# A change to a kernel

A Trainium2 kernel in raw Bass. Each change is traced through the code before it is run; then its result is given, and at the end why.

## The inputs

From the reference program:

~~~python
D_MODEL = 1024
BATCH = 1
SEQ = 512
DEPTH = 1
DEC_BATCH = 8
DEC_SEQ = 4
PAST_LEN = 1024
PAGE_SIZE = 128
GLA_HEADS = 4
GLA_DK = 64
GLA_DV = 128
GLA_GATE_RANK = 16
GLA_TAU = 16.0
GLA_CHUNK = 16
GLA_WIDTH = GLA_HEADS * GLA_DV
NSA_HEADS = 8
NSA_KV_GROUPS = 2
NSA_REP = NSA_HEADS // NSA_KV_GROUPS
NSA_DH = 64
NSA_WIDTH = NSA_HEADS * NSA_DH
KV_WIDTH = NSA_KV_GROUPS * NSA_DH
CMP_STRIDE = 16
CMP_LEN = 2 * CMP_STRIDE
SEL_BLOCK = 64
SEL_PER = SEL_BLOCK // CMP_STRIDE
SEL_TOP_N = 16
WINDOW = 512
Q_BLOCK = 64
D_FF = 2816
CONV_W = 3
RMS_EPS = 1e-6
BIG = 1e30
IN_SIZES = (GLA_HEADS * GLA_DK, GLA_HEADS * GLA_DK, GLA_WIDTH, GLA_GATE_RANK, GLA_WIDTH,
            NSA_WIDTH, KV_WIDTH, KV_WIDTH, KV_WIDTH, KV_WIDTH, KV_WIDTH, KV_WIDTH, 3 * NSA_HEADS)
D_IN = sum(IN_SIZES)
kernel_name = "hymba_gla_nsa_convffn_step"
~~~

The reference program's inputs, by name, type and shape:

~~~text
x_prompt: float32 [1, 512, 1024]
x_sample: float32 [8, 4, 1024]
cache_kv: float32 [1, 80, 128, 4, 2, 64]
cache_win: float32 [1, 8, 512, 2, 2, 64]
state_gla: float32 [1, 8, 4, 64, 128]
state_conv: float32 [1, 8, 2, 2816]
page_table: int32 [8, 8]
c_prompt: float32 [1, 1024]
c_sample: float32 [8, 1024]
norm1: float32 [1, 1024]
norm2: float32 [1, 1024]
w_ada: float32 [1, 1024, 6144]
b_ada: float32 [1, 6144]
w_in: float32 [1, 1024, 2856]
w_gla_a: float32 [1, 16, 256]
b_gla_a: float32 [1, 256]
gla_norm: float32 [1, 512]
q_norm: float32 [1, 64]
kc_norm: float32 [1, 64]
ks_norm: float32 [1, 64]
kw_norm: float32 [1, 64]
w_ck: float32 [1, 32, 64, 64]
w_cv: float32 [1, 32, 64, 64]
nsa_norm: float32 [1, 512]
w_out: float32 [1, 1024, 1024]
w_up: float32 [1, 1024, 2816]
w_gate: float32 [1, 1024, 2816]
conv_w: float32 [1, 3, 2816]
conv_b: float32 [1, 2816]
w_down: float32 [1, 2816, 1024]
~~~

## The kernel

This version passes the check below. Parts that the changes do not touch are left out, as marked.

~~~python
from contextlib import ExitStack
import numpy as np
import concourse.bass as bass
# ... lines 4 to 9 stand in the diff
P = 128
D = 1024
KD = D // P
SEQ = 512
NB = 8
TS = 4
NS = NB * TS
PAIRS = NB // 2
PR = 2 * 8 * TS
TOK = SEQ + NS
HALF = TOK // 2
QT = SEQ // P
TILES = QT + 1
ROWS = [P] * QT + [NS]
PAST = 1024
PAGES = PAST // P
H = 4
# ... lines 27 to 30 left out
G = 2
R = 4
# ... lines 33 to 39 left out
DF = 2816
FT = DF // P
# ... lines 42 to 46 left out
Z_GV, Z_Q, Z_KC, Z_VC, Z_KS, Z_VS, Z_KW, Z_VW, Z_NG = 0, 512, 1024, 1152, 1280, 1408, 1536, 1664, 1792
ZW = Z_NG + 3 * G * R
# ... lines 49 to 52 left out
SLOT = KD * 528
# ... lines 54 to 68 left out
UNITS = projection_units()
EARLY = 14
def constant_columns():
    at, cols = 0, {}
# ... lines 73 to 80 left out
def constants():
# ... lines 82 to 106 left out
    col = np.arange(NS)
# ... lines 108 to 120 left out
class Steps:
    def __init__(self, eng, sem):
        self.eng, self.sem, self.base, self.n, self.i, self.per = eng, sem, 0, 0, None, 0
    def mark(self, ins):
        ins.then_inc(self.sem, 1)
        self.n += 1
    def settle(self):
        at = self.base + self.n
        self.eng.wait_ge(self.sem, at if self.i is None else self.i * self.per + at)
    def link(self, ins):
        self.mark(ins)
        self.settle()
    def enter(self, i, per):
        self.base, self.n, self.i, self.per = self.base + self.n, 0, i, per
    def leave(self, turns):
        assert self.n == self.per, (self.n, self.per)
        self.base, self.n, self.i = self.base + turns * self.per, 0, None
def hybrid_layer(nc, A, out, cst):
    scr_gate = nc.dram_tensor("scr_gate", (2, G * R, TS, 3, PAIRS), F32, kind="Internal").ap()
    scr_o = nc.dram_tensor("scr_o", (NB, G, R, TS, DH), F32, kind="Internal").ap()
    with ExitStack() as ctx:
        def sb(name, shape, dt=F32):
            return ctx.enter_context(nc.sbuf_tensor(name, shape, dt))
        def sem(name):
            return ctx.enter_context(nc.semaphore(name))
        ctx.enter_context(nc.allow_non_contiguous_dma(reason="small gathers of gates and scalars"))
        twin = [ctx.enter_context(nc.psum_tensor(f"bank{n}", [P, 2, 512], F32)) for n in ("01", "23", "47", "56")]
# ... lines 148 to 160 stand in the diff
        conv = sb("conv", [P, FT, 20])
        cT = sb("cT", [P, KD * SEQS])
        sq = sb("sq", [P, TILES, 12])
        gates = sb("gates", [P, TILES, 24])
        qgain = sb("qgain", [P, 1])
# ... lines 166 to 172 stand in the diff
            for s in shape:
                n *= s
            v = room[0:rows, a:a + n]
            if len(shape) == 2:
                return v.rearrange("p (a b) -> p a b", b=shape[1])
            if len(shape) == 3:
                return v.rearrange("p (a b c) -> p a b c", b=shape[1], c=shape[2])
            return v
# ... lines 181 to 190 left out
        zf = z[:, :, :].rearrange("p a b -> p (a b)")
# ... lines 192 to 236 left out
        pc, pg, pb = [at(10688 + 64 * n, NCS, rows=PR) for n in range(3)]
        pb = pb[:, 0:14]
        peq = at(10832, 14, rows=PR)
        drop = at(10848, NSEL, rows=PR)
        dsm = at(10864, 20, rows=PR)
# ... lines 242 to 252 stand in the diff
        cols_t, cols_ok, cexp_ok, csil_ok, cT_t, cT_ok, conv_t, conv_ok = map(
            sem, ("cols_t", "cols_ok", "cexp_ok", "csil_ok", "cT_t", "cT_ok", "conv_t", "conv_ok"))
        ada_out, ada_row, ada_t, mod_ok = map(sem, ("ada_out", "ada_row", "ada_t", "mod_ok"))
        ssq_ok, rstd_ok, xn_ok, xn_t, feat_ok = map(sem, ("ssq_ok", "rstd_ok", "xn_ok", "xn_t", "feat_ok"))
        unit_out, unit_act, unit_dve, samp_out, samp_ok = map(
            sem, ("unit_out", "unit_act", "unit_dve", "samp_out", "samp_ok"))
        qsq_ok, qss_ok, qrs_ok, qn_ok, q_t, qT_ok, k_t, kT_ok, kv_ok = map(
            sem, ("qsq_ok", "qss_ok", "qrs_ok", "qn_ok", "q_t", "qT_ok", "k_t", "kT_ok", "kv_ok"))
        gexp_ok, gate_ok = map(sem, ("gexp_ok", "gate_ok"))
        la_out, la_ok, lal_ok, lag_ok, b_out, b_ok, dl_ok, ex_ok, glaq_ok = map(
            sem, ("la_out", "la_ok", "lal_ok", "lag_ok", "b_out", "b_ok", "dl_ok", "ex_ok", "glaq_ok"))
        dec_ok, keyc_ok, att_out, att_ok, o_out, o_ok = map(
# ... lines 265 to 271 stand in the diff
            sem, ("cs_out", "cs_ok", "ce_ok", "cp_ok", "cpt_out", "cpt_ok", "co_out", "co_ok"))
        qcur_ok, s_out, s_ok, e_ok, t_out, t_ok, pv_out, pv_ok = map(
            sem, ("qcur_ok", "s_out", "s_ok", "e_ok", "t_out", "t_ok", "pv_out", "pv_ok"))
        ld_k, ld_kw, v_free, passed = [sem("ld_k0"), sem("ld_k1")], sem("ld_kw"), sem("v_free"), sem("passed")
        ld_v, dt_out, dt_act, dq_ok, dn_ok = map(sem, ("ld_v", "dt_out", "dt_act", "dq_ok", "dn_ok"))
        da_pe, da_dve, da_act = map(sem, ("da_pe", "da_dve", "da_act"))
# ... lines 278 to 284 stand in the diff
        ut_t, ut_ok = sem("ut_t"), sem("ut_ok")
        dve_steps, act_steps, pool_steps = sem("dve_steps"), sem("act_steps"), sem("pool_steps")
        GD = 16
        ATT = [(g, br, t) for g in range(G) for br in range(2) for t in range(QT)]
        DONE = []
# ... lines 290 to 306 left out
        def unit_home(unit):
            kind, _, (name, j), _, width = unit
            if kind == "t":
                return z[0:ROWS[j], j, name:name + width]
            return {"gqk": gqk[:, j, 0:SEQ], "ga": gaT[:, 0:SEQ], "gr": gr[:, j, 0:SEQ]}[name]
        def piece_home(s, w):
            if w == 6:
                return dTw[:, s, :]
# ... lines 315 to 328 stand in the diff
            for name, first, n in (("norm1", 0, 8), ("norm2", 8, 8), ("b_ada", 16, 48), ("gla_norm", 66, 4)):
                sp.dma_start(rows[first:first + n, :],
                             A[name].rearrange("l (k p) -> (l k) p", p=P)).then_inc(ld_rows, 16)
            for name, row in (("kc_norm", 64), ("q_norm", 65)):
                for g in range(G):
                    sp.dma_start(rows[row:row + 1, g * DH:(g + 1) * DH], A[name]).then_inc(ld_rows, 16)
            nsa_rows = A["nsa_norm"].rearrange("l (g r d) -> (l r) g d", g=G, r=R)
            for g in range(G):
                sp.dma_start(rows[70:74, g * DH:(g + 1) * DH], nsa_rows[:, g, :]).then_inc(ld_rows, 16)
            w_ada = A["w_ada"].rearrange("l (k p) n -> (l p) k n", p=P)
            w_in = A["w_in"].rearrange("l (k p) n -> (l p) k n", p=P)
            for n, item in enumerate(STREAM):
# ... lines 341 to 346 left out
                if n == 6:
                    sp.wait_ge(xn_ok, TILES)
                    sp.dma_start(s0, A["state_gla"].rearrange("l b (p hh) d e -> (l hh d) b p e", p=2)).then_inc(ld_s0, 16)
                if n == 1:
                    sp.dma_start(x[:, 0:QT, :],
                                 A["x_prompt"].rearrange("b (t p) d -> (b p) t d", p=P)).then_inc(ld_x, 16)
                    sp.dma_start(x[0:NS, QT, :],
                                 A["x_sample"].rearrange("b t d -> (b t) d")).then_inc(ld_x, 16)
                if n == 3:
                    sp.dma_start(frows[0:16, :],
                                 A["state_conv"].rearrange("l b k f -> (l b k) f")).then_inc(ld_frows, 16)
                    sp.dma_start(frows[16:19, :], A["conv_w"][0]).then_inc(ld_frows, 16)
                    sp.dma_start(frows[19:20, :], A["conv_b"]).then_inc(ld_frows, 16)
                    sp.dma_start(wga[:, :], A["w_gla_a"][0]).then_inc(ld_small, 16)
                    sp.dma_start(bga[:, :], A["b_gla_a"]).then_inc(ld_small, 16)
                    for j, name in enumerate(("ks_norm", "kw_norm")):
                        sp.dma_start(kgain[:, j, :], A[name][0].partition_broadcast(P)).then_inc(ld_small, 16)
                    sp.dma_start(table[:, :],
                                 A["page_table"].rearrange("b n -> (b n)").unsqueeze(0)).then_inc(ld_small, 16)
# ... lines 366 to 368 left out
            for kv, name in enumerate(("w_ck", "w_cv")):
                for g in range(G):
                    sp.dma_start(wc[g * DH:(g + 1) * DH, kv, :, g * DH:(g + 1) * DH],
                                 A[name][0].rearrange("j d e -> d j e")).then_inc(ld_wc, 16)
# ... lines 373 to 375 left out
            sp.sem_inc(dt_out, 7)
# ... lines 377 to 381 left out
            def load_keys(i):
                for s in range(2):
                    for n, page in enumerate(page_numbers(i, s)):
                        if n % 4 == 0:
                            primed(sp, dt_out, i * 14 + (7 * s + 3 * (n // 4 + 1)))
                        sp.dma_start(kpage[:, n, :],
                                     cache[bass.ds(page, 1), :, 0:384].rearrange("a p c -> (a p) c")).then_inc(ld_k[n // 4], 16)
# ... lines 389 to 391 left out
            def load_values(i):
                for s in range(2):
# ... lines 394 to 396 left out
                    for n, page in enumerate(pages):
                        sp.dma_start(vpage[:, s, n * P:(n + 1) * P],
                                     cache[bass.ds(page, 1), :, 384:512].rearrange("a p c -> (a p) c")).then_inc(ld_v, 16)
                    sp.dma_start(vwin[:, s, :].rearrange("p (t c) -> p t c", c=P),
                                 window[bass.ds(i * 2 + s, 1)].rearrange(
# ... lines 402 to 404 left out
            with sp.Fori(0, PAIRS - 1) as i:
                load_keys(i + 1)
                load_values(i + 1)
            w_out = A["w_out"][0]
            sp.wait_ge(da_pe, 8 * (PAIRS - 1) + 3)
# ... lines 410 to 420 stand in the diff
                    for g in range(G):
# ... lines 422 to 444 stand in the diff
            for s in (ld_cond, ld_const, ld_consts):
                sp.wait_ge(s, 16)
        @block.gpsimd
        def _(pool):
            kv_p, kv_s, win_p, win_s = out[2], out[3], out[4], out[5]
            pool.dma_start(win_s[0, :, 0:WIN - TS].rearrange("b k a g d -> b (k a g d)"),
                           A["cache_win"][0, :, TS:WIN].rearrange("b k a g d -> b (k a g d)")).then_inc(st, 16)
            pool.wait_ge(ld_consts, 16)
            pool.wait_ge(o_ok, 2 * QT)
            for b in range(NB // 2):
                pool.tensor_scalar(vm[0][:, b, :], z[0:NS, QT, 0:H * DV], const("seqmask", NS)[:, b:b + 1], None,
# ... lines 456 to 473 left out
            pool.dma_start(kv_p[0, 0].rearrange("(t p) a g d -> p t (a g d)", p=P),
                           z[:, 0:QT, Z_KC:Z_KW]).then_inc(st, 16)
            pool.dma_start(kv_s[0].rearrange("b t a g d -> (b t) (a g d)"), z[0:NS, QT, Z_KC:Z_KW]).then_inc(st, 16)
            pool.dma_start(win_p[0, 0].rearrange("(t p) a g d -> p t (a g d)", p=P),
                           z[:, 0:QT, Z_KW:Z_NG]).then_inc(st, 16)
            for b in range(NB):
                pool.dma_start(win_s[0, b, WIN - TS:WIN].rearrange("t a g d -> t (a g d)"),
                               z[b * TS:(b + 1) * TS, QT, Z_KW:Z_NG]).then_inc(st, 16)
            pool.wait_ge(st_gate, 16 * NB)
            pool.wait_ge(st_gla, 32)
            pool.dma_start(gdec, scr_gate.rearrange("s h t j n -> (s h t) j n")).then_inc(st_o, 16)
            with pool.Fori(0, PAIRS) as i:
                primed(pool, da_dve, i * 10 + 10)
                for s in range(2):
                    for g in range(G):
# ... lines 489 to 504 stand in the diff
                return pe.transpose(dst, src, ident[0:n, 0:n])
            pe.wait_ge(ld_const, 16)
            pe.wait_ge(ld_rows, 16 * 10)
            flip(bank[0][:, 0:74], rows, 74).then_inc(cols_t, 1)
            pe.wait_ge(csil_ok, 1)
            flip(bank[1][:, 0:KD * SEQS], cexp, KD * SEQS).then_inc(cT_t, 1)
            def norm_transposes(turn):
                pe.wait_ge(xn_ok, TILES * (turn + 1))
                for k in range(KD):
                    if k >= 4:
                        pe.wait_ge(feat_ok, 10 * turn + k - 3)
# ... lines 516 to 539 left out
            def unit_product(u):
                kind, n, dst, c0, width = UNITS[u]
# ... lines 542 to 576 left out
            pe.wait_ge(feat_ok, 10)
# ... lines 578 to 585 left out
            for t in range(TILES):
                dst = bank[4 + t // 2][0:ROWS[t], (t % 2) * 256:(t % 2 + 1) * 256]
# ... lines 588 to 606 left out
            for step in range(2 * QT):
# ... lines 608 to 625 left out
                for hh in range(2):
                    part, head = slice(hh * DK, (hh + 1) * DK), 2 * p + hh
                    v = z[:, t, head * DV:(head + 1) * DV]
                    dst = bank[6 + hh][:, 0:P]
# ... lines 630 to 663 left out
            for half in range(2):
                pe.wait_ge(vm_ok, NB // 2 * (half + 1))
# ... lines 666 to 679 left out
            pe.wait_ge(qn_ok, TILES)
# ... lines 681 to 737 left out
            with pe.Fori(0, R) as i:
                def scores(u):
                    g, br, t = ATT[u]
                    primed(pe, s_ok, i * 16 + max(u - 3, 0))
                    pe.matmul(bank[u % 4][:, 0:(t + 1) * P], qcur[g * DH:(g + 1) * DH, t * P:(t + 1) * P],
                              kT[g * DH:(g + 1) * DH, 2 + br, 0:(t + 1) * P], start=True, stop=True).then_inc(s_out, 1)
# ... lines 744 to 772 left out
            def piece(i, v):
# ... lines 774 to 780 left out
                for q in range(4):
                    src = kwin[:, q, :] if w == 6 else kpage[:, (w // 3) * 4 + q, (w % 3) * P:(w % 3 + 1) * P]
                    last = flip(bank[v % 2][:, q * P:(q + 1) * P], src)
                last.then_inc(dt_out, 1)
            def sample_turn(i, following):
# ... lines 786 to 793 left out
                pe.sem_inc(passed, 1)
# ... lines 795 to 811 left out
                pe.sem_inc(passed, 1)
# ... lines 813 to 816 left out
                pe.sem_inc(passed, 1)
# ... lines 818 to 822 left out
                pe.matmul(bank[4][0:PR, 96:128], q, kT[:, 3, SEQ:TOK], start=True, stop=True).then_inc(da_pe, 1)
                pieces(2, 4)
                primed(pe, da_dve, i * 10 + 7)
                pe.sem_inc(passed, 1)
# ... lines 827 to 829 left out
                pe.sem_inc(passed, 1)
# ... lines 831 to 837 left out
                pe.sem_inc(passed, 1)
# ... lines 839 to 857 left out
            for k in range(KD):
                if k >= 7:
                    pe.wait_ge(mx_ok, k - 6)
                for t in range(QT):
                    last = flip(bank[k % 7][:, t * P:(t + 1) * P], z[:, t, k * P:(k + 1) * P])
                last.then_inc(mx_t, 1)
            pe.wait_ge(mx_dve, 2)
# ... lines 865 to 903 stand in the diff
            pe.wait_ge(gel_ok, FT)
            for f in range(FT):
                last = flip(bank[f // 4][0:18, (f % 4) * P:(f % 4 + 1) * P], utail[:, f, :])
# ... lines 907 to 913 stand in the diff
            steps = Steps(a, act_steps)
            def root(dst, src, scale):
                steps.link(a.activation(dst, src, ACT.Ln, bias=eps[0:src.shape[0]], scale=scale))
                return a.activation(dst, dst, ACT.Exp, scale=-0.5)
            a.wait_ge(ld_cond, 32)
            a.activation(cexp, cond, ACT.Exp, scale=-1.0).then_inc(cexp_ok, 1)
            a.wait_ge(ld_const, 16)
            def norm_roots(turn):
                for t in range(TILES):
                    m = ROWS[t]
                    steps.link(a.activation(junk[0:m], x[0:m, t, :], ACT.Square, accum_out=nss[0:m, t:t + 1]))
                root(nss[:, :], nss[:, :], 1.0 / D).then_inc(rstd_ok, 1)
# ... lines 926 to 928 left out
            def unit_out_of_bank(n):
                home = unit_home(UNITS[n])
                a.wait_ge(unit_out, n + 1)
                a.activation(home, unit_bank(n)[0:home.shape[0], 0:home.shape[-1]], ACT.Copy).then_inc(unit_act, 1)
# ... lines 933 to 978 left out
            a.wait_ge(qss_ok, TILES)
            root(sq[:, :, :], sq[:, :, :], 1.0 / DH).then_inc(qrs_ok, 1)
            a.activation(gates[:, 0:QT, :], z[:, 0:QT, Z_NG:ZW], ACT.Exp, scale=-1.0)
            a.activation(gates[0:NS, QT, :], z[0:NS, QT, Z_NG:ZW], ACT.Exp, scale=-1.0).then_inc(gexp_ok, 1)
            for r in range(R):
                a.wait_ge(q_t, r + 1)
                a.activation(qT[:, r, 0:SEQ], bank[4 + r][:, :], ACT.Copy, scale=qgain[:, 0:1]).then_inc(qT_ok, 1)
# ... lines 986 to 988 left out
            a.activation(silu, gr[:, :, :], ACT.Exp, scale=-1.0).then_inc(mx_act, 1)
# ... lines 990 to 997 left out
            a.wait_ge(gs_ok, TILES)
            root(gss[:, :, 0:H], gss[:, :, 0:H], 1.0 / DV).then_inc(mx_act, 1)
# ... lines 1000 to 1005 left out
            with a.Fori(0, R) as i:
# ... lines 1007 to 1013 left out
                for u in range(16):
# ... lines 1015 to 1019 left out
                    a.activation(pt[u % 2][:, 0:n], bank[4 + u % 2][:, 0:n], ACT.Copy).then_inc(t_ok, 1)
            primed(a, pv_ok, 64)
            def piece(i, v):
                primed(a, dt_out, i * 14 + (v + 8))
                a.activation(piece_home(v // 7, v % 7), bank[v % 2][:, :], ACT.Copy).then_inc(dt_act, 1)
# ... lines 1025 to 1047 left out
            for t in range(QT):
                steps.link(a.activation(at(4608, 512), z[:, t, 512:1024], ACT.Square, accum_out=gss[:, t, H:H + 1]))
            root(gss[:, 0:QT, H], gss[:, 0:QT, H], 1.0 / (G * R * DH)).then_inc(mx_act, 1)
            a.wait_ge(st_o, GD + 16 * 2 * NB)
            for b in range(NB):
                for g in range(G):
                    a.dma_start(z[b * TS:(b + 1) * TS, QT, Z_Q:Z_Q + 512].rearrange(
                        "t (r g d) -> t r g d", g=G, d=DH)[:, :, g, :],
                        scr_o[b, g].rearrange("r t d -> t r d")).then_inc(ld_o, 16)
            a.wait_ge(ld_o, 16 * 2 * NB)
# ... lines 1058 to 1066 stand in the diff
                    n = i * 2 + s
# ... lines 1068 to 1074 stand in the diff
                    a.activation(utail[:, bass.ds(n, 1), 0:2].rearrange("p a c -> p (a c)"), up[:, SEQ - 2:SEQ], ACT.Copy)
                    a.activation(cv[:, s, :], up, ACT.Identity, bias=taps[:, 19:20],
                                 scale=taps[:, 18:19]).then_inc(cv_ok, 1)
                    steps.settle()
                    a.activation(utail[:, bass.ds(n, 1), 2:18].rearrange("p a (b c) -> p (a b) c", c=2),
                                 inp[:, :, 4:6], ACT.Copy)
# ... lines 1081 to 1086 stand in the diff
            link = steps.link
            v.memset(nss[:, :], 1.0)
            v.memset(gss[:, :, :], 1.0)
            v.memset(sq[:, :, :], 1.0).then_inc(init_ok, 1)
            v.wait_ge(ld_cond, 32)
# ... lines 1092 to 1101 left out
            def norm_rows(turn):
                v.wait_ge(rstd_ok, turn + 1)
# ... lines 1104 to 1106 left out
            def norm(turn):
                first = 3 * KD * turn
                v.wait_ge(mod_ok, 4 if turn == 0 else 12)
# ... lines 1110 to 1112 left out
                for k in range(KD):
                    v.wait_ge(xn_t, 9 * turn + k + 1)
                    v.tensor_scalar(feat[:, k, 0:SEQ], bank[k % 4][:, :], gain[:, k, 0:1], mod[:, first + k, 0:1],
                                    ALU.mult, ALU.add).then_inc(feat_ok, 1)
                v.wait_ge(xn_t, 9 * turn + 9)
                src = bank[6][:, 0:KD * NS].rearrange("p (k b t) -> p k b t", k=KD, t=TS)
                dst = per_seq(feat[:, :, SEQ:TOK])
                v.tensor_tensor(dst, src, spread(gain[:, :, 1:SEQS], TS), ALU.mult).then_inc(feat_ok, 1)
                v.wait_ge(feat_ok, 10 * turn + 9)
                v.tensor_tensor(dst, dst, spread(mod[:, first:first + KD, 1:SEQS], TS), ALU.add).then_inc(feat_ok, 1)
# ... lines 1123 to 1142 left out
            v.tensor_copy(conv[:, :, :], bank[7][:, 0:FT * 20].rearrange("p (f c) -> p f c", c=20)).then_inc(conv_ok, 1)
# ... lines 1144 to 1160 left out
            for j, (m, tiles) in enumerate(((P, slice(0, QT)), (NS, slice(QT, TILES)))):
                v.wait_ge(lal_ok, j + 1)
                v.scalar_tensor_tensor(out=la[0:m, tiles, :], in0=la[0:m, tiles, :], scalar=0.0, in1=lt[0:m, tiles, :],
                                       op0=ALU.min, op1=ALU.subtract).then_inc(lag_ok, 1)
# ... lines 1165 to 1181 left out
            v.tensor_tensor(efac, bT[:, :, P - 1:SEQ:P], ref[:, :, :, NCH - 1], ALU.subtract).then_inc(dl_ok, 1)
# ... lines 1183 to 1190 left out
            v.tensor_tensor(kds, kds, gqk[:, 2:4, SEQ:TOK], ALU.mult).then_inc(glaq_ok, 1)
# ... lines 1192 to 1240 left out
            v.wait_ge(vm_ok, NB)
            v.tensor_copy(z[0:NS, QT, 0:H * DV], bank[6][0:NS, :]).then_inc(sg_ok, 1)
            for half in range(2):
                v.wait_ge(sg_out, 4 + half)
# ... lines 1245 to 1256 left out
            for t in range(TILES):
                m = ROWS[t]
                src = z[0:m, t, Z_Q:Z_KC].rearrange("p (g r d) -> p g r d", g=G, r=R)
                dst = qn[0:m, t, :].rearrange("p (r g d) -> p g r d", g=G, r=R)
                rs = sq[0:m, t, 0:8].rearrange("p (g r) -> p g r", g=G)
                v.tensor_tensor(dst, src, spread(rs, DH), ALU.mult).then_inc(qn_ok, 1)
# ... lines 1263 to 1285 left out
            for j in range(4):
                v.wait_ge(k_t, j + 1)
                v.tensor_copy(kT[:, j, 0:SEQ], bank[4 + j][:, :]).then_inc(kT_ok, 1)
            v.wait_ge(k_t, 5)
            v.tensor_copy(kT[:, 2:4, SEQ:TOK], bank[1][:, 0:2 * NS].rearrange("p (j n) -> p j n", j=2)).then_inc(kT_ok, 1)
# ... lines 1291 to 1303 left out
            v.wait_ge(mx_act, TILES + 2)
# ... lines 1305 to 1324 left out
            for t in range(QT):
# ... lines 1326 to 1337 left out
                v.tensor_tensor(s, spread(mn, 32), s, ALU.subtract).then_inc(cs_ok, 1)
# ... lines 1339 to 1350 left out
            with v.Fori(0, R) as i:
# ... lines 1352 to 1360 left out
                def biased(u):
# ... lines 1362 to 1365 left out
                    v.sem_inc(passed, 1)
# ... lines 1367 to 1394 left out
            def sample_turn(i, following):
# ... lines 1396 to 1411 left out
                v.sem_inc(passed, 1)
# ... lines 1413 to 1460 left out
            v.wait_ge(mx_act, TILES + 3)
# ... lines 1462 to 1464 left out
            for k in range(KD):
                v.wait_ge(mx_t, k + 1)
                if k < H:
                    v.tensor_tensor(feat[:, k, 0:SEQ], bank[k % 7][:, :], gr[:, k, 0:SEQ], ALU.mult).then_inc(mx_ok, 1)
                else:
                    v.tensor_scalar(feat[:, k, 0:SEQ], bank[k % 7][:, :], cols[:, 66 + k:67 + k], None, ALU.mult).then_inc(mx_ok, 1)
            v.wait_ge(mx_act, TILES + 4)
            v.tensor_scalar(z[0:NS, QT, 512:1024], z[0:NS, QT, 512:1024], gss[0:NS, QT, H:H + 1], None,
                            ALU.mult).then_inc(mx_dve, 1)
            v.wait_ge(mx_t, KD + 1)
            tail = bank[7][:, 0:KD * NS].rearrange("p (k n) -> p k n", k=KD)
            v.tensor_tensor(feat[:, 0:H, SEQ:TOK], tail[:, 0:H, :], gr[:, :, SEQ:TOK], ALU.mult).then_inc(mx_ok, 1)
            v.tensor_tensor(feat[:, H:KD, SEQ:TOK], tail[:, H:KD, :], spread(cols[:, 66 + H:66 + KD], NS),
                            ALU.mult).then_inc(mx_ok, 1)
            def residual(first):
                gate = (2 + 3 * first) * KD
# ... lines 1481 to 1487 stand in the diff
                            primed(v, yt_out, i * 2 + KD * first)
                        m = mod[:, bass.ds(i * 2 + (gate + s), 1), :].rearrange("p a c -> p (a c)")
                        v.tensor_scalar(yT[:, s, 0:SEQ], span[s][:, 0:SEQ], m[:, 0:1], None, ALU.mult).then_inc(y_ok[s], 1)
                        v.tensor_tensor(per_seq(yT[:, s, SEQ:TOK]), per_seq(span[s][:, SEQ:TOK]),
                                        spread(m[:, 1:SEQS], TS), ALU.mult).then_inc(y_ok[s], 1)
                        primed(v, yt_out, n + 1)
                        col = bass.ds(i * 2 * P + s * P, P)
                        xp = x[:, 0:QT, col]
                        v.tensor_tensor(xp, bank[4 + s][:, :].rearrange("p (t c) -> p t c", t=QT), xp,
                                        ALU.add).then_inc(res_ok[s], 1)
# ... lines 1498 to 1507 stand in the diff
                    n = i * 2 + s
                    up = span[2 * s]
                    taps = conv[:, bass.ds(n, 1), :].rearrange("p a c -> p (a c)")
                    inp = cin[:, s, :].rearrange("p (b c) -> p b c", c=6)
                    c, cs_ = cv[:, s, 0:SEQ], per_seq(cv[:, s, SEQ:TOK])
                    v.wait_ge(cv_ok, n + 1)
                    steps.mark(v.scalar_tensor_tensor(out=c[:, 1:SEQ], in0=up[:, 0:SEQ - 1], scalar=taps[:, 17:18],
                                                      in1=c[:, 1:SEQ], op0=ALU.mult, op1=ALU.add))
                    steps.mark(v.scalar_tensor_tensor(out=cs_, in0=inp[:, :, 1:5], scalar=taps[:, 17:18], in1=cs_,
                                                      op0=ALU.mult, op1=ALU.add))
                    steps.settle()
# ... lines 1519 to 1521 left out
                                           op0=ALU.mult, op1=ALU.add).then_inc(cvd_ok, 1)
                    v.wait_ge(gel_ok, n + 1)
                    a_ = act[:, bass.ds(n, 1), :].rearrange("p a c -> p (a c)")
                    v.tensor_tensor(a_, span[2 * s + 1], cv[:, s, :], ALU.mult).then_inc(a_ok[s], 1)
                steps.leave(FT // 2)
            for b in range(6):
# ... lines 1528 to 1533 stand in the diff
        'kc_norm', 'ks_norm', 'kw_norm', 'w_ck', 'w_cv', 'nsa_norm', 'w_out', 'w_up', 'w_gate', 'conv_w',
        'conv_b', 'w_down']
_OUTS = [(1, SEQ, D), (NB, TS, D), (1, 1, SEQ, 4, G, DH), (1, NB, TS, 4, G, DH), (1, 1, WIN, 2, G, DH),
         (1, NB, WIN, 2, G, DH), (1, 1, H, DK, DV), (1, NB, H, DK, DV), (1, 1, 2, DF), (1, NB, 2, DF)]
def kernel(**inputs):
# ... lines 1539 to 1552 left out
~~~

## The check

Each version is built for the chip and then run in the instruction-level simulator with its race detector on. The run must end, and the outputs must be finite and agree with the reference within bounds. A version can fail by a data race, a semaphore race, a deadlock, NaN or inf, wrong values, a read of memory that it has not written, or a refusal by the build. The simulator fills memory that was never written with NaN and refuses most reads of bytes that still belong to an earlier tile.

## Change 1, to the kernel above

~~~diff
--- before.py
+++ after.py
@@ -4,6 +4,7 @@
 from concourse import mybir
 F32 = mybir.dt.float32
 I32 = mybir.dt.int32
+F32R = mybir.dt.float32r
 ALU = mybir.AluOpType
 ACT = mybir.ActivationFunctionType
 AX = mybir.AxisListType
@@ -148,13 +149,23 @@
         bank = [twin[n][:, h, :] for n, h in ((0, 0), (0, 1), (1, 0), (1, 1), (2, 0), (3, 0), (3, 1), (2, 1))]
         wide = twin[3]
         span = [b[:, :, :].rearrange("p h n -> p (h n)")[:, 512 - HALF:512 - HALF + TOK] for b in twin]
+        shapes = {
+            "feat": [P, KD, TOK],
+            "ring": [P, 2, SLOT],
+            "z": [P, TILES, ZW],
+            "gr": [P, H, TOK],
+            "qk": [P, R + 4, TOK],
+            "room": [P, 14000 + TILES * D],
+        }
+        with ExitStack() as scope:
+            feat, ring, z, gr, qk, room = [scope.enter_context(nc.sbuf_tensor(n, sh, F32)) for n, sh in shapes.items()]
+        same_place = {n: sb(n + "_r", sh, F32R) for n, sh in shapes.items()}
+        qT, kT = qk[:, 0:R, :], qk[:, R:R + 4, :]
+        def rounded(ap):
+            return bass.AP(tensor=same_place[ap.tensor.name], offset=ap.offset, ap=ap.ap)
+        def high_part(ap):
+            return rounded(ap).bitcast(F32)
         cs = sb("cs", [P, CW])
-        feat = sb("feat", [P, KD, TOK])
-        ring = sb("ring", [P, 2, SLOT])
-        z = sb("z", [P, TILES, ZW])
-        gr = sb("gr", [P, H, TOK])
-        qT = sb("qT", [P, R, TOK])
-        kT = sb("kT", [P, 4, TOK])
         mod = sb("mod", [P, 6 * KD, SEQS])
         gain = sb("gain", [P, KD, SEQS])
         cols = sb("cols", [P, 74])
@@ -166,7 +177,6 @@
         nss = sb("nss", [P, TILES])
         gss = sb("gss", [P, TILES, H + 1])
         table = sb("table", [1, NB * PAGES], I32)
-        room = sb("room", [P, 14000 + TILES * D])
         x = room[:, 14000:14000 + TILES * D].rearrange("p (t d) -> p t d", d=D)
         def at(a, *shape, rows=P):
             n = 1
@@ -242,11 +252,19 @@
         dacc = at(10888, PAIRS * P, rows=PR)
         gdec = at(13464, 3, PAIRS, rows=PR)
         act = at(0, FT, TOK)
-        cin = at(11968, 2, NB * 6)
-        yT = at(12900, 2, TOK)
-        cv = zf[:, 0:2 * TOK].rearrange("p (a b) -> p a b", a=2)
-        utail = zf[:, 1088:1088 + FT * 18].rearrange("p (f c) -> p f c", c=18)
-        ustage = zf[0:18, 2048:2048 + DF]
+        yT, cv = [zf[:, n * TOK:(n + 2) * TOK].rearrange("p (a b) -> p a b", a=2) for n in (0, 2)]
+        utail = zf[:, 2176:2176 + FT * 18].rearrange("p (f c) -> p f c", c=18)
+        cin = zf[:, 2576:2576 + 2 * NB * 6].rearrange("p (a b) -> p a b", a=2)
+        ustage = zf[0:18, 2672:2672 + DF]
+        def act_high(k):
+            return feat[:, k, :] if k < KD else qk[:, k - KD, :] if k < 2 * KD else gr[:, k - 2 * KD, :] \
+                if k < 2 * KD + H else at(FT * TOK, 2, TOK)[:, k - 2 * KD - H, :]
+        rf = ring[:, :, :].rearrange("p a b -> p (a b)")
+        w_raw, w_high, w_low = [[rf[:, (a + s) * KD * P:(a + s + 1) * KD * P] for s in range(2)] for a in (0, 2, 4)]
+        u_raw = [zf[:, 4984 + s * 2 * KD * P:4984 + (s + 1) * 2 * KD * P] for s in range(2)]
+        u_high, u_low = [[ring[:, s, a * KD * P:(a + 2) * KD * P] for s in range(2)] for a in (0, 2)]
+        d_low = [zf[:, 6264:6264 + FT * P], rf[:, FT * P:2 * FT * P]]
+        d_high = [rf[:, 0:FT * P], rf[:, 2 * FT * P:3 * FT * P]]
         ld_cond, ld_rows, ld_const, ld_consts, ld_x, ld_frows, ld_small = map(
             sem, ("ld_cond", "ld_rows", "ld_const", "ld_consts", "ld_x", "ld_frows", "ld_small"))
         ld_place = [sem(f"ld_place{n}") for n in range(4)]
@@ -265,7 +283,7 @@
             sem, ("dec_ok", "keyc_ok", "att_out", "att_ok", "o_out", "o_ok"))
         ld_s0, vm_ok, sg_out, sg_ok = map(sem, ("ld_s0", "vm_ok", "sg_out", "sg_ok"))
         gla_over, bd_zero, ld_wc = map(sem, ("gla_over", "bd_zero", "ld_wc"))
-        st = sem("st")
+        st, st_y = sem("st"), sem("st_y")
         st_gla, st_gate = sem("st_gla"), sem("st_gate")
         cmp_pe, cmp_dve, cmp_act = map(sem, ("cmp_pe", "cmp_dve", "cmp_act"))
         cs_out, cs_ok, ce_ok, cp_ok, cpt_out, cpt_ok, co_out, co_ok = map(
@@ -278,7 +296,11 @@
         st_o, ld_o = map(sem, ("st_o", "ld_o"))
         mx_act, mx_dve, mx_t, mx_ok = map(sem, ("mx_act", "mx_dve", "mx_t", "mx_ok"))
         gs_ok, init_ok = sem("gs_ok"), sem("init_ok")
-        ld_w, ld_u, ld_d = [[sem(f"ld_{n}{k}") for k in range(2)] for n in "wud"]
+        ld_w, ld_u = [[sem(f"ld_{n}{k}") for k in range(2)] for n in "wu"]
+        ld_d = [[sem(f"ld_d{k}{h}") for h in range(2)] for k in range(2)]
+        w_high_ok, w_split, u_split, d_high_ok, d_split = map(
+            sem, ("w_high_ok", "w_split", "u_split", "d_high_ok", "d_split"))
+        fh_ok, fl_ok, ah_ok, al_ok = map(sem, ("fh_ok", "fl_ok", "ah_ok", "al_ok"))
         y_ok, res_ok, a_ok = [[sem(f"{n}_ok{k}") for k in range(2)] for n in ("y", "res", "a")]
         y_out, yt_out = map(sem, ("y_out", "yt_out"))
         u_out, cv_ok, cvd_ok, gel_ok = map(sem, ("u_out", "cv_ok", "cvd_ok", "gel_ok"))
@@ -315,14 +337,17 @@
             half = slice((w // 3) * 512, (w // 3 + 1) * 512)
             return dTs[:, s, half] if w % 3 == 2 else dTc[:, w % 3, s, half]
         PRIMED = [s_ok, t_ok, pv_ok, pv_out, t_out, s_out, dt_out, da_dve, yt_out, v_free,
-                  y_out, u_out, *y_ok, *res_ok, *a_ok]
+                  *y_ok, *res_ok, *a_ok]
+        PRIMED_TWICE = [y_out, u_out, w_split, u_split]
         def primed(eng, s, n):
-            eng.wait_ge(s, n + 1)
+            eng.wait_ge(s, n + (2 if s in PRIMED_TWICE else 1))
         block = ctx.enter_context(nc.Block())
         @block.sync
         def _(sp):
             for s in PRIMED:
                 sp.sem_inc(s, 1)
+            for s in PRIMED_TWICE:
+                sp.sem_inc(s, 2)
             sp.dma_start(cond[0:KD, :], A["c_prompt"].rearrange("s (k p) -> (s k) p", p=P)).then_inc(ld_cond, 16)
             sp.dma_start(cond[KD:SEQS * KD, :], A["c_sample"].rearrange("s (k p) -> (s k) p", p=P)).then_inc(ld_cond, 16)
             sp.dma_start(cs[:, 0:P + 1], cst[:, 0:P + 1]).then_inc(ld_const, 16)
@@ -410,11 +435,10 @@
             primed(sp, v_free, PAIRS)
             sp.dma_start(x[:, 0:QT, :], A["x_prompt"].rearrange("b (t p) d -> (b p) t d", p=P)).then_inc(ld_x, 16)
             sp.dma_start(x[0:NS, QT, :], A["x_sample"].rearrange("b t d -> (b t) d")).then_inc(ld_x, 16)
-            sp.sem_inc(y_out, 1)
             with sp.Fori(0, KD // 2) as i:
                 for s in range(2):
-                    primed(sp, y_out, i * 2 + s)
-                    slot = ring[:, s, 0:KD * P].rearrange("p (k n) -> p k n", k=KD)
+                    primed(sp, w_split, i * 2 + (s - 1))
+                    slot = w_raw[s].rearrange("p (k n) -> p k n", k=KD)
                     col = bass.ds(i * 2 * P + s * P, P)
                     sp.dma_start(slot[:, 0:H, :], w_out[0:H * DV, col].rearrange(
                         "(k p) n -> p k n", p=P)).then_inc(ld_w[s], 16)
@@ -422,23 +446,43 @@
                         sp.dma_start(slot[g * DH:(g + 1) * DH, H:KD, :],
                                      w_out[H * DV + g * R * DH:H * DV + (g + 1) * R * DH, col].rearrange(
                                          "(r d) n -> d r n", d=DH)).then_inc(ld_w[s], 16)
-            primed(sp, y_out, KD + 1)
-            sp.sem_inc(u_out, 1)
+            sp.wait_ge(mx_t, KD + 1)
+            sp.wait_ge(st, 16 * 12)
             w_ug = [A[n][0].rearrange("(k p) n -> p k n", p=P) for n in ("w_up", "w_gate")]
             with sp.Fori(0, FT // 2) as i:
                 for s in range(2):
-                    primed(sp, u_out, i * 2 + s)
+                    primed(sp, u_split, i * 2 + (s - 1))
                     for j in range(2):
-                        sp.dma_start(ring[:, s, j * KD * P:(j + 1) * KD * P].rearrange("p (k n) -> p k n", k=KD),
+                        sp.dma_start(u_raw[s][:, j * KD * P:(j + 1) * KD * P].rearrange("p (k n) -> p k n", k=KD),
                                      w_ug[j][:, :, bass.ds(i * 2 * P + s * P, P)]).then_inc(ld_u[s], 16)
-            w_down = A["w_down"][0].rearrange("(k p) n -> p k n", p=P)
-            primed(sp, u_out, FT + 1)
-            with sp.Fori(0, KD // 2) as i:
-                for s in range(2):
-                    primed(sp, y_out, i * 2 + (KD + s))
-                    sp.dma_start(ring[:, s, 0:FT * P].rearrange("p (k n) -> p k n", k=FT),
-                                 w_down[:, :, bass.ds(i * 2 * P + s * P, P)]).then_inc(ld_d[s], 16)
-            sp.wait_ge(st, 16 * 30)
+            w_down = A["w_down"][0].rearrange("(h k p) n -> h p k n", p=P, h=2)
+            y_p, y_s = out[0].rearrange("b (t p) d -> (b p) t d", p=P), out[1].rearrange("b t d -> (b t) d")
+            def load_down(i, s):
+                for h in range(2):
+                    half = slice(h * FT // 2 * P, (h + 1) * FT // 2 * P)
+                    sp.dma_start(d_low[s][:, half].rearrange("p (k n) -> p k n", k=FT // 2),
+                                 w_down[h][:, :, bass.ds(i * 2 * P + s * P, P)]).then_inc(ld_d[s][h], 16)
+            def store_result(i, s):
+                primed(sp, res_ok[s], i * 2 + (KD + 2))
+                col = bass.ds(i * 2 * P + s * P, P)
+                sp.dma_start(y_p[:, :, col], x[:, 0:QT, col]).then_inc(st_y, 16)
+                sp.dma_start(y_s[:, col], x[0:NS, QT, col]).then_inc(st_y, 16)
+            primed(sp, u_split, FT)
+            load_down(0, 0)
+            primed(sp, u_out, FT)
+            load_down(0, 1)
+            sp.wait_ge(ut_ok, 6)
+            sp.dma_start(out[8].rearrange("l b k f -> (l b k) f"), ustage[0:2, :]).then_inc(st_y, 16)
+            sp.dma_start(out[9].rearrange("l b k f -> (l b k) f"), ustage[2:18, :]).then_inc(st_y, 16)
+            with sp.Fori(0, KD // 2 - 1) as i:
+                for s in range(2):
+                    primed(sp, y_out, i * 2 + (KD + 1 + s))
+                    load_down(i + 1, s)
+                    store_result(i, s)
+            for s in range(2):
+                store_result(KD // 2 - 1, s)
+            sp.wait_ge(st, 16 * 12)
+            sp.wait_ge(st_y, 16 * (2 + 2 * KD))
             sp.wait_ge(st_gla, 32)
             sp.wait_ge(st_gate, 16 * NB)
             sp.wait_ge(st_o, GD + 16 * 2 * NB)
@@ -489,16 +533,32 @@
                         dst = scr_o[bass.ds(i * 2 + s, 1), g].rearrange("b r t d -> (b r t) d")
                         pool.dma_start(dst, dacc[s * NS + g * R * TS:s * NS + (g + 1) * R * TS,
                                                  bass.ds(i * P + g * DH, DH)]).then_inc(st_o, 16)
-            pool.wait_ge(ut_ok, 6)
-            pool.dma_start(out[8].rearrange("l b k f -> (l b k) f"), ustage[0:2, :]).then_inc(st, 16)
-            pool.dma_start(out[9].rearrange("l b k f -> (l b k) f"), ustage[2:18, :]).then_inc(st, 16)
-            y_p, y_s = out[0].rearrange("b (t p) d -> (b p) t d", p=P), out[1].rearrange("b t d -> (b t) d")
+            steps = Steps(pool, pool_steps)
             with pool.Fori(0, KD // 2) as i:
                 for s in range(2):
-                    primed(pool, res_ok[s], i * 2 + (KD + 2))
-                    col = bass.ds(i * 2 * P + s * P, P)
-                    pool.dma_start(y_p[:, :, col], x[:, 0:QT, col]).then_inc(st, 16)
-                    pool.dma_start(y_s[:, col], x[0:NS, QT, col]).then_inc(st, 16)
+                    pool.wait_ge(w_high_ok, i * 2 + (s + 1))
+                    pool.tensor_tensor(rounded(w_low[s]), w_raw[s], high_part(w_high[s]), ALU.subtract).then_inc(w_split, 1)
+            for k in range(5, KD):
+                pool.wait_ge(fh_ok, 9 + k + 1)
+                pool.tensor_tensor(rounded(feat[:, k, 0:SEQ]), feat[:, k, 0:SEQ], high_part(qk[:, k, 0:SEQ]),
+                                   ALU.subtract).then_inc(fl_ok, 1)
+            primed(pool, y_out, KD)
+            with pool.Fori(0, FT // 2) as i:
+                steps.enter(i, 2)
+                for s in range(2):
+                    pool.wait_ge(ld_u[s], i * 32 + 32)
+                    primed(pool, u_out, i * 2 + (s - 1))
+                    pool.sem_inc(passed, 1)
+                    steps.link(pool.tensor_copy(rounded(u_high[s]), u_raw[s]))
+                    pool.tensor_tensor(rounded(u_low[s]), u_raw[s], high_part(u_high[s]), ALU.subtract).then_inc(u_split, 1)
+                steps.leave(FT // 2)
+            with pool.Fori(0, KD // 2) as i:
+                for s in range(2):
+                    for h in range(2):
+                        half = slice(h * FT // 2 * P, (h + 1) * FT // 2 * P)
+                        pool.wait_ge(d_high_ok, i * 4 + (2 * s + h + 1))
+                        pool.tensor_tensor(rounded(d_low[s][:, half]), d_low[s][:, half], high_part(d_high[s][:, half]),
+                                           ALU.subtract).then_inc(d_split, 1)
         @block.tensor
         def _(pe):
             def flip(dst, src, n=P):
@@ -865,39 +925,50 @@
             for k in range(KD):
                 last = flip(bank[7][:, k * NS:(k + 1) * NS], z[0:NS, QT, k * P:(k + 1) * P], NS)
             last.then_inc(mx_t, 1)
-            def residual_product(ld, tiles, per_load, first):
+            def split_product(dst, high, low, x_high, x_low, first, last):
+                pe.matmul(dst, rounded(high), rounded(x_high), start=first, stop=False)
+                pe.matmul(dst, rounded(high), rounded(x_low), start=False, stop=False)
+                return pe.matmul(dst, rounded(low), rounded(x_high), start=False, stop=last)
+            def residual_product(first):
+                tiles = FT if first else KD
                 with pe.Fori(0, KD // 2) as i:
                     for s in range(2):
-                        pe.wait_ge(ld[s], i * per_load + per_load)
+                        if not first:
+                            primed(pe, w_split, i * 2 + (s + 1))
                         primed(pe, y_ok[s], i * 2 + KD * first)
-                        w = ring[:, s, 0:tiles * P].rearrange("p (k n) -> p k n", k=tiles)
-                        src = feat if tiles == KD else act
+                        high, low = (d_high[s], d_low[s]) if first else (w_high[s], w_low[s])
                         for half in (slice(0, HALF), slice(HALF, TOK)):
                             for k in range(tiles):
-                                last = pe.matmul(span[s][:, half], w[:, k, :], src[:, k, half],
-                                                 start=(k == 0), stop=(k == tiles - 1))
+                                if first and half.start == 0:
+                                    if k % (FT // 2) == 0:
+                                        pe.wait_ge(d_split, i * 4 + (2 * s + k // (FT // 2) + 1))
+                                    pe.wait_ge(al_ok, k + 1)
+                                x_high, x_low = (act_high(k), act[:, k]) if first else (qk[:, k], feat[:, k])
+                                last = split_product(span[s][:, half], high[:, k * P:(k + 1) * P],
+                                                     low[:, k * P:(k + 1) * P], x_high[:, half], x_low[:, half],
+                                                     k == 0, k == tiles - 1)
                         last.then_inc(y_out, 1)
                         primed(pe, y_ok[s], i * 2 + (KD * first + 2))
                         primed(pe, res_ok[s], i * 2 + KD * first)
                         for t in range(QT):
                             flip(bank[4 + s][:, t * P:(t + 1) * P], yT[:, s, t * P:(t + 1) * P])
                         flip(bank[6 + s][0:NS, 0:P], yT[:, s, SEQ:TOK]).then_inc(yt_out, 1)
-            pe.wait_ge(mx_ok, KD + 2)
-            residual_product(ld_w, KD, 48, 0)
+            pe.wait_ge(fl_ok, 9)
+            residual_product(0)
             primed(pe, res_ok[0], KD)
             primed(pe, res_ok[1], KD)
             norm_transposes(1)
-            pe.wait_ge(feat_ok, 20)
+            pe.wait_ge(fl_ok, 18)
             with pe.Fori(0, FT // 2) as i:
                 for s in range(2):
-                    pe.wait_ge(ld_u[s], i * 32 + 32)
+                    primed(pe, u_split, i * 2 + (s + 1))
                     primed(pe, a_ok[s], i)
-                    w = ring[:, s, 0:2 * KD * P].rearrange("p (j k n) -> p j k n", j=2, k=KD)
                     for j in range(2):
                         for half in (slice(0, HALF), slice(HALF, TOK)):
                             for k in range(KD):
-                                last = pe.matmul(span[2 * s + j][:, half], w[:, j, k, :], feat[:, k, half],
-                                                 start=(k == 0), stop=(k == KD - 1))
+                                w = slice((j * KD + k) * P, (j * KD + k + 1) * P)
+                                last = split_product(span[2 * s + j][:, half], u_high[s][:, w], u_low[s][:, w],
+                                                     qk[:, k, half], feat[:, k, half], k == 0, k == KD - 1)
                     last.then_inc(u_out, 1)
             primed(pe, a_ok[0], FT // 2)
             primed(pe, a_ok[1], FT // 2)
@@ -907,7 +978,7 @@
                 if f % 4 == 3 or f == FT - 1:
                     last.then_inc(ut_t, 1)
             pe.wait_ge(ut_ok, 6)
-            residual_product(ld_d, FT, 16, 1)
+            residual_product(1)
         @block.scalar
         def _(act_eng):
             a = act_eng
@@ -1058,9 +1129,23 @@
             steps.link(a.activation(at(4608, 512)[0:NS], z[0:NS, QT, 512:1024], ACT.Square,
                                     accum_out=gss[0:NS, QT, H:H + 1]))
             root(gss[0:NS, QT, H:H + 1], gss[0:NS, QT, H:H + 1], 1.0 / (G * R * DH)).then_inc(mx_act, 1)
+            def rounded_features(turn, ready, n):
+                for k in range(KD):
+                    a.wait_ge(ready, n + k + 1)
+                    a.activation(rounded(qk[:, k, 0:SEQ]), feat[:, k, 0:SEQ], ACT.Copy).then_inc(fh_ok, 1)
+                a.wait_ge(ready, n + KD + 2)
+                a.activation(rounded(qk[:, :, SEQ:TOK]), feat[:, :, SEQ:TOK], ACT.Copy).then_inc(fh_ok, 1)
+            rounded_features(0, mx_ok, 0)
+            with a.Fori(0, KD // 2) as i:
+                for s in range(2):
+                    a.wait_ge(ld_w[s], i * 48 + 48)
+                    primed(a, y_out, i * 2 + (s - 1))
+                    a.sem_inc(passed, 1)
+                    a.activation(rounded(w_high[s]), w_raw[s], ACT.Copy).then_inc(w_high_ok, 1)
             primed(a, res_ok[0], KD)
             primed(a, res_ok[1], KD)
             norm_roots(1)
+            rounded_features(1, feat_ok, 10)
             with a.Fori(0, FT // 2) as i:
                 steps.enter(i, 4)
                 for s in range(2):
@@ -1068,7 +1153,7 @@
                     up = span[2 * s]
                     taps = conv[:, bass.ds(n, 1), :].rearrange("p a c -> p (a c)")
                     inp = cin[:, s, :].rearrange("p (b c) -> p b c", c=6)
-                    primed(a, u_out, n + 2)
+                    primed(a, u_out, n + 1)
                     primed(a, a_ok[s], i)
                     steps.mark(a.activation(inp[:, :, 2:6], per_seq(up[:, SEQ:TOK]), ACT.Copy))
                     steps.mark(a.activation(inp[:, :, 0:2], taps[:, 0:16].rearrange("p (b c) -> p b c", c=2), ACT.Copy))
@@ -1081,6 +1166,23 @@
                     a.wait_ge(cvd_ok, n + 1)
                     a.activation(cv[:, s, :], cv[:, s, :], ACT.Gelu_apprx_tanh).then_inc(gel_ok, 1)
                 steps.leave(FT // 2)
+            primed(a, u_out, FT)
+            primed(a, a_ok[0], FT // 2)
+            primed(a, a_ok[1], FT // 2)
+            def rounded_down(i, s, h):
+                half = slice(h * FT // 2 * P, (h + 1) * FT // 2 * P)
+                a.wait_ge(ld_d[s][h], i * 16 + 16)
+                a.activation(rounded(d_high[s][:, half]), d_low[s][:, half], ACT.Copy).then_inc(d_high_ok, 1)
+            for h in range(2):
+                rounded_down(0, 0, h)
+                for k in range(h * FT // 2, (h + 1) * FT // 2):
+                    a.activation(rounded(act_high(k)), act[:, k, :], ACT.Copy).then_inc(ah_ok, 1)
+            for h in range(2):
+                rounded_down(0, 1, h)
+            with a.Fori(0, KD // 2 - 1) as i:
+                for s in range(2):
+                    for h in range(2):
+                        rounded_down(i + 1, s, h)
         @block.vector
         def _(v):
             steps = Steps(v, dve_steps)
@@ -1481,7 +1583,7 @@
                 with v.Fori(0, KD // 2) as i:
                     for s in range(2):
                         n = i * 2 + (s + KD * first)
-                        primed(v, y_out, n + 2)
+                        primed(v, y_out, n + 1)
                         if s == 0:
                             primed(v, yt_out, i * 2 + KD * first)
                         else:
@@ -1498,10 +1600,20 @@
                         xs = x[0:NS, QT, col]
                         v.tensor_tensor(xs, bank[6 + s][0:NS, 0:P], xs, ALU.add).then_inc(res_ok[s], 1)
             v.wait_ge(ld_x, 64)
+            v.wait_ge(st, 16 * 12)
+            def feature_rest(turn, tiles):
+                for k in range(tiles):
+                    v.wait_ge(fh_ok, 9 * turn + k + 1)
+                    v.tensor_tensor(rounded(feat[:, k, 0:SEQ]), feat[:, k, 0:SEQ], high_part(qk[:, k, 0:SEQ]),
+                                    ALU.subtract).then_inc(fl_ok, 1)
+                v.wait_ge(fh_ok, 9 * turn + 9)
+                v.tensor_tensor(rounded(feat[:, :, SEQ:TOK]), feat[:, :, SEQ:TOK], high_part(qk[:, :, SEQ:TOK]),
+                                ALU.subtract).then_inc(fl_ok, 1)
+            feature_rest(0, KD)
             residual(0)
             norm_rows(1)
             norm(1)
-            v.wait_ge(st, 16 * 12)
+            feature_rest(1, 5)
             with v.Fori(0, FT // 2) as i:
                 steps.enter(i, 2 * 2)
                 for s in range(2):
@@ -1528,6 +1640,9 @@
                 v.wait_ge(ut_t, b + 1)
                 n = min(512, DF - b * 512)
                 v.tensor_copy(ustage[:, b * 512:b * 512 + n], bank[b][0:18, 0:n]).then_inc(ut_ok, 1)
+            for k in range(FT):
+                v.wait_ge(ah_ok, k + 1)
+                v.tensor_tensor(rounded(act[:, k, :]), act[:, k, :], high_part(act_high(k)), ALU.subtract).then_inc(al_ok, 1)
             residual(1)
 _INS = ['x_prompt', 'x_sample', 'cache_kv', 'cache_win', 'state_gla', 'state_conv', 'page_table', 'c_prompt',
         'c_sample', 'norm1', 'norm2', 'w_ada', 'b_ada', 'w_in', 'w_gla_a', 'b_gla_a', 'gla_norm', 'q_norm',
~~~

### Trace

1. Hunks in order.
- `F32R` added.
- `feat, ring, z, gr, qk, room` are allocated as F32 in a scope that closes, then again as F32R under `n + "_r"`. `rounded` and `high_part` address the second set.
- `yT` and `cin` move into `zf`; `cv, utail, ustage` move within it. New views: `act_high`, `w_*`, `u_*`, `d_*`.
- New semaphores, `st_y`, and `PRIMED_TWICE`.
- sp: the w and u loads go to the raw views, those of d to `d_low`, and the stores of `y_p`, `y_s`, `out[8]` and `out[9]` move here from pool.
- pool: computes the low parts of w, features 5..7, u and d.
- pe: `split_product` issues three matmuls per k.
- Scalar: high parts and `rounded_down`.
- Vector: `feature_rest`, low part of `act`.

2. Layout. TOK=544, HALF=272, FT=22, SLOT=4224, ZW=1816, so `zf` holds 9080 elements and `rf` 8448.
- `zf`: yT 0:1088, cv 1088:2176, utail 2176:2572, cin 2576:2672, ustage 2672:5488 on rows 0:18, u_raw[0] 4984:7032, u_raw[1] 7032:9080, d_low[0] 6264:9080.
- `rf`: w_raw 0:2048, w_high 2048:4096, w_low 4096:6144. u_high[0] 0:2048, u_low[0] 2048:4096, u_high[1] 4224:6272, u_low[1] 6272:8320. d_high[0] 0:2816, d_low[1] 2816:5632, d_high[1] 5632:8448.
- `act_high(20..21)` is room 11968:13056, below `x` at 14000.
All views are in bounds. `qk` replaces qT and kT at equal size, so space does not grow if the second set lands on the freed addresses. The allocator is not printed.

3. Who writes the `_r` names first? `rounded(w_high)`, `rounded(qk)`, `rounded(act_high)` and the low parts are each written by Scalar, Vector or pool through `rounded`, then read through `rounded` or `high_part`. Every PE read of an `_r` name has a writer under that name. The Trainium skill does not say whether GpSimd may write float32r, so operand legality stays open.

4. `PRIMED_TWICE`: `primed(n)` means n real increments, with n=-1 waiting for value 1.
- w loop, sp slot m=2i+s waits for m-1 splits. m=3 needs 2 splits, so pool has finished slot 1, and Scalar too through `w_high_ok`. m=7 needs 6, covering slot 5.
- Scalar waits `y_out` m-1 before writing w_high[s], so the product of slot m-2 is done. Pool's write of w_low follows through `w_high_ok`.
- PE waits for m+1 splits.
- First load into rf 0:1024 at m=0 follows `primed(sp, v_free, PAIRS)`. Earlier users of `ring` are in lines left out.
The w pipeline counts agree.

5. Features. Turn 0 gives 9 `fh_ok` and 9 `fl_ok`, all `fl_ok` from Vector, and PE waits 9. Turn 1 gives Vector 5+1 and pool 3, total 18, and PE waits 18, the full count. Pool's first turn-1 increment waits `fh_ok` 15, which follows `feat_ok` of norm(1), which follows PE's `norm_transposes(1)`, so the wait for 9 cannot be met by it. Scalar rewrites `qk` for turn 1 after `primed(a, res_ok[s], KD)`, past the last w product. Closed by those waits.

6. u loop. sp waits `mx_t` 9 and `st` 192 before u_raw overwrites z. `st` counts 1+3+8=12 printed pool DMAs, matching `16 * 12`. Pool waits `primed(pool, y_out, KD)` before u_high replaces the w views. Slot m=2 waits `u_out` 1 and m=21 waits 20, covering slot m-2. Vector's `st` wait precedes its writes of yT in zf 0:1088, and PE's reads of z precede `y_out`. `ustage` 4984:5488 overlaps u_raw[0]: it is written after `ut_t`, which follows all 22 `u_split`. Ordered.

7. First d loads. `load_down(0, 0)` writes zf 6264:9080 after `primed(sp, u_split, FT)`, clear of ustage's end at 5488. `load_down(0, 1)` writes rf 2816:5632 after `primed(sp, u_out, FT)`. Scalar's first writes of d_high and `act_high` follow `primed(a, u_out, FT)` and `a_ok` at 11 each. In the loop sp waits `primed(sp, y_out, i * 2 + (KD + 1 + s))`: i=0, s=0 needs 9, the product of d slot 0, before reloading d_low[0]. `rounded_down(i + 1, s, h)` waits `ld_d` 32, 48, 64 and inherits that order. PE waits `d_split` 1,2 then 3,4, up to 16. Pool gives 16.

8. Deadlock? `store_result(0, s)` waits `res_ok[s]` 10 real: two per residual trip, 8 from the first residual. Vector s=0 has `primed(v, y_out, n + 1)` = 9, then `yt_out` 9, given by PE after slot 0, whose loads were issued before the loop. sp then waits `y_out` 10 for slot 1, also already loaded. Last stores need 16. `st_y` totals 2+16 DMAs, as `16 * (2 + 2 * KD)`. Vector reaches the `al_ok` loop after `ut_ok`, before `residual(1)`, and `ah_ok` does not depend on it. No cycle.

9. Vector's neighbours. `feature_rest(0, KD)` rewrites `feat` after `fh_ok`, which follows `mx_ok` k+1 for tile k and 10 for the tail, so Vector's own earlier writes have completed. `norm(1)` rewrites `feat` after PE's `xn_t`. The `act` low part waits `ah_ok`, behind `a_ok`. Covered.

10. Does the moved `yT` collide with `cv`, or `cin` with z readers? yT's last PE read in residual 0 precedes `u_out`, and cv is disjoint anyway. `yT` in residual 1 is disjoint from ustage, which sp's DMA reads after `ut_ok` 6. `cin` and `utail` are written after `u_out`; PE has `fl_ok` 9, behind Vector's `st` wait. Ordered by transitivity.

11. Same-engine reuse on pool. `steps.link` orders the copy before the subtract. The next copy into u_high[s] waits `u_out`, behind PE's `u_split` wait, so the earlier subtract has finished reading. In the d loop, Scalar's rewrite of d_high[s] follows `ld_d`, `y_out`, `d_split`. Sound.

12. Semaphore races. `ld_d[s][h]` has one DMA in flight each. `ld_w[s]` takes three DMAs, waited at the full 48, and the next three issue only after `w_split`. `ld_u` likewise at 32. `primed(a, y_out, -1)` waits for value 1 against a single increment of 2, so one increment meets it. The removed `sp.sem_inc(y_out, 1)` is compensated: Vector's value was n+3 and is n+1+2.

13. PSUM and values. HALF splits each span at the bank boundary: 240:512 and 512:784. Each group has `start=first` on its first matmul only. Scalar's new work touches no PSUM. The sum high·high + high·low + low·high drops only low·low, small against the product.

14. Weighing. No unordered access, wrong count or wait cycle appears in the printed lines. The riskiest new access is the DMA into d_low[0] over u_raw, closed by `primed(sp, u_split, FT)`, with the reload closed by the `y_out` wait. What remains open is the build's acceptance of float32r writers and of the overlaid tensors, and the wait for value 1 on twice-primed semaphores. The forecast is a pass, with a build refusal the likeliest alternative.

Verdict before the run: it passes the check (chance of passing: 60 in 100).

### Result

The version passed the check.

## Why change 1 passed

A near version read memory that it had not written, or went out of bounds:

~~~text
RuntimeError: Attempt to read data for sbuf tensor qk (id: 10) accessed memory that's potentially conflicting with
  - qk_r (line 144, 
~~~

From that version to this one (the hunks that bear on the fault; 7 others are left out):

~~~diff
--- before.py
+++ after.py
@@ -164,4 +164,6 @@
         def rounded(ap):
             return bass.AP(tensor=same_place[ap.tensor.name], offset=ap.offset, ap=ap.ap)
+        def high_part(ap):
+            return rounded(ap).bitcast(F32)
         cs = sb("cs", [P, CW])
         mod = sb("mod", [P, 6 * KD, SEQS])
@@ -535,8 +538,8 @@
                 for s in range(2):
                     pool.wait_ge(w_high_ok, i * 2 + (s + 1))
-                    pool.tensor_tensor(rounded(w_low[s]), w_raw[s], w_high[s], ALU.subtract).then_inc(w_split, 1)
+                    pool.tensor_tensor(rounded(w_low[s]), w_raw[s], high_part(w_high[s]), ALU.subtract).then_inc(w_split, 1)
             for k in range(5, KD):
                 pool.wait_ge(fh_ok, 9 + k + 1)
-                pool.tensor_tensor(rounded(feat[:, k, 0:SEQ]), feat[:, k, 0:SEQ], qk[:, k, 0:SEQ],
+                pool.tensor_tensor(rounded(feat[:, k, 0:SEQ]), feat[:, k, 0:SEQ], high_part(qk[:, k, 0:SEQ]),
                                    ALU.subtract).then_inc(fl_ok, 1)
             primed(pool, y_out, KD)
@@ -1602,8 +1605,8 @@
                 for k in range(tiles):
                     v.wait_ge(fh_ok, 9 * turn + k + 1)
-                    v.tensor_tensor(rounded(feat[:, k, 0:SEQ]), feat[:, k, 0:SEQ], qk[:, k, 0:SEQ],
+                    v.tensor_tensor(rounded(feat[:, k, 0:SEQ]), feat[:, k, 0:SEQ], high_part(qk[:, k, 0:SEQ]),
                                     ALU.subtract).then_inc(fl_ok, 1)
                 v.wait_ge(fh_ok, 9 * turn + 9)
-                v.tensor_tensor(rounded(feat[:, :, SEQ:TOK]), feat[:, :, SEQ:TOK], qk[:, :, SEQ:TOK],
+                v.tensor_tensor(rounded(feat[:, :, SEQ:TOK]), feat[:, :, SEQ:TOK], high_part(qk[:, :, SEQ:TOK]),
                                 ALU.subtract).then_inc(fl_ok, 1)
             feature_rest(0, KD)
~~~

Six tensors exist twice on the same bytes: an F32 name such as `qk`, and its F32R twin `qk_r` in `same_place`. The fragile place is the subtraction that forms each low part, because it reads back a high part just written through `rounded`. The rule comes from the message and the simulator's check: most reads under one tensor name are refused while those bytes belong to another name.

In the near version ScalarE wrote `rounded(qk[:, k, 0:SEQ])`, so under `qk_r`, and `feature_rest` read plain `qk[:, k, 0:SEQ]`. The message names that pair of tensors: a read of `qk` "potentially conflicting with" `qk_r`. It names no instruction. The reader is likely the first one, `feature_rest(0, KD)` at k=0 on VectorE.

`high_part` returns `rounded(ap).bitcast(F32)`, so the read stays on `qk_r`, the name that wrote the bytes. For `qk` the hunks shown apply it in both `feature_rest` subtractions and in pool's loop over tiles 5 to 7; the read of `w_high[s]` gets it too. The `fh_ok` waits are the same in both versions, so for these reads the hunks shown change only the name, not the wait. If both names share addresses, as the message implies, the near version would likely have read the same bytes on a chip (not run). The pass settles nothing about float32r writes from GpSimd on the chip.

The trace in hindsight. The forecast was right. Step 3 decided it: each high and low part is written through `rounded` and read through `rounded` or `high_part`.

Step 14 ranked the DMA into d_low[0] as the riskiest access, while the near run broke on the two names for one region.

Step 2 rested on the unprinted allocator and step 4 on left-out users of `ring`. Step 6's count of 12 `st` increments covered printed lines only.

The pass settles three doubts for this check. The build accepts float32r outputs from pool, ScalarE and VectorE. It accepts the overlaid tensors. The waits for value 1 on twice-primed semaphores raise no semaphore race.

To carry over. When a change gives the same SBUF bytes two tensor names, as with an F32 tensor and its F32R twin, check for every new read which name last wrote those bytes. For most reads a correct semaphore wait does not satisfy the simulator if the read uses the other name.
